# A change to a kernel

A Trainium2 kernel in raw Bass. Each change is traced through the code before it is run; then its result is given, and at the end why.

## The inputs

From the reference program:

~~~python
D_MODEL = 2048
BATCH = 1
SEQ = 256
DEPTH = 1
N_META = 16
NORM_EPS = 1e-6
L2_EPS = 1e-6
GDN_HEADS = 8
GDN_DK = 128
GDN_DV = 128
GDN_CONV = 4
GDN_CHUNK = 64
MLA_HEADS = 8
MLA_Q_LORA = 768
MLA_KV_LORA = 512
MLA_D_NOPE = 128
MLA_D_ROPE = 64
MLA_DV = 128
ROPE_THETA = 10000.0
ATTN_BLOCK = 128
RWKV_HEADS = 16
RWKV_N = 64
RWKV_W = RWKV_HEADS * RWKV_N
RWKV_DECAY_LORA = 64
RWKV_A_LORA = 64
RWKV_G_LORA = 160
RWKV_LN_EPS = 64e-5
RWKV_IN = 3 * RWKV_W + RWKV_DECAY_LORA + RWKV_A_LORA + RWKV_G_LORA
N_BRANCH = 3
BRANCH_W = 1024
N_GROUPS = 4
EXPERTS_PER_GROUP = 8
N_EXPERTS = N_GROUPS * EXPERTS_PER_GROUP
TOP_K = 2
D_EXPERT = 512
MOE_BLOCK = 128
GDN_QK = GDN_HEADS * GDN_DK
GDN_VW = GDN_HEADS * GDN_DV
IN_SPLITS = (GDN_QK, GDN_QK, GDN_VW, GDN_VW, GDN_HEADS, GDN_HEADS,
             MLA_Q_LORA, MLA_KV_LORA, MLA_D_ROPE, RWKV_IN, N_BRANCH * D_MODEL)
D_IN = sum(IN_SPLITS)
kernel_name = 'hybrid_gdn_mla_rwkv7_hmoe'
F32 = jnp.float32
~~~

The reference program's inputs, by name, type and shape:

~~~text
x: float32 [1, 256, 2048]
meta_tokens: float32 [16, 2048]
norm_mix: float32 [1, 2048]
w_in: float32 [1, 2048, 14960]
gdn_conv: float32 [1, 4, 3072]
gdn_a_log: float32 [1, 8]
gdn_dt_bias: float32 [1, 8]
gdn_norm: float32 [1, 128]
mla_q_norm: float32 [1, 768]
mla_w_q_up: float32 [1, 768, 1536]
mla_kv_norm: float32 [1, 512]
mla_w_kv_up: float32 [1, 512, 2048]
rwkv_mu: float32 [1, 3360]
rwkv_w0: float32 [1, 1024]
rwkv_w2: float32 [1, 64, 1024]
rwkv_a0: float32 [1, 1024]
rwkv_a2: float32 [1, 64, 1024]
rwkv_g2: float32 [1, 160, 1024]
rwkv_k_k: float32 [1, 1024]
rwkv_k_a: float32 [1, 1024]
rwkv_r_k: float32 [1, 16, 64]
rwkv_ln_w: float32 [1, 1024]
rwkv_ln_b: float32 [1, 1024]
w_branch: float32 [1, 3, 1024, 2048]
w_out: float32 [1, 2048, 2048]
norm_ffn: float32 [1, 2048]
w_router_group: float32 [1, 2048, 4]
b_router_group: float32 [1, 4]
w_router_expert: float32 [1, 2048, 32]
b_router_expert: float32 [1, 32]
w_exp_gate: float32 [1, 32, 2048, 512]
w_exp_up: float32 [1, 32, 2048, 512]
w_exp_down: float32 [1, 32, 512, 2048]
norm_final: float32 [2048]
~~~

## The kernel

This version passes the check below. Parts that the changes do not touch are left out, as marked.

~~~python
from contextlib import ExitStack
import numpy as np
import concourse.bass as bass
from concourse import mybir
ALU = mybir.AluOpType
ACT = mybir.ActivationFunctionType
AX = mybir.AxisListType
F32 = mybir.dt.float32
I32 = mybir.dt.int32
U32 = mybir.dt.uint32
ds = bass.ds
D, SEQ, META = 2048, 256, 16
# ... lines 13 to 17 left out
KT = D // 128
# ... lines 19 to 26 left out
NE, NG, EPG, DE = 32, 4, 8, 512
CAP = 64
# ... lines 29 to 49 left out
def constants():
# ... lines 51 to 66 left out
    lt = (p % 32)[:, None] < q[None]
# ... lines 68 to 86 left out
    put("iota8", np.tile(np.arange(8)[None], (128, 1)))
    put("iota32", np.tile(np.arange(32)[None], (128, 1)))
# ... lines 89 to 116 left out
N_MERGE = 86
N_OUT = N_MERGE + 72
M_SMALL, M_QKV, M_QUP, M_KVUP, M_Z, M_RKV, M_LORA = 0, 15, 39, 55, 75, 83, 107
M_MERGE = 131
M_OUT = M_MERGE + 96
def uses_with(n):
    if n < N_QUP:
        return n + 1
    if n < N_KVUP:
        return M_QUP + 2 * (n - N_QUP) + 2
    if n < N_Z:
        return M_KVUP + 5 * (n - N_KVUP) + 5
    if n < N_LORA:
        return M_Z + n - N_Z + 1
    if n < N_MERGE:
        return M_LORA + (16 if n == N_LORA else 24)
    if n < N_OUT:
        pair, what = divmod(n - N_MERGE, 3)
        return M_MERGE + 4 * pair + (4, 1, 3)[what]
    return M_OUT + 2 * ((n - N_OUT) // 2) + 2
BRANCHES = (1, 0, 2)
def program(nc, x, meta, par, con, w_in, w_q_up, w_kv_up, w2, a2, g2, w_branch, w_out,
# ... lines 139 to 146 left out
    with ExitStack() as ctx:
        def sem(name):
            return ctx.enter_context(nc.semaphore(name))
        arena = ctx.enter_context(nc.sbuf_tensor("arena", [128, 53200], F32))
        psum = [ctx.enter_context(nc.psum_tensor(f"bank{i}", [128, 512], F32)) for i in range(8)]
        place = [0]
        def view(at, *shape):
            n = int(np.prod(shape))
            a = arena[:, at:at + n]
            if len(shape) == 2:
                a = a.rearrange("p (a b) -> p a b", a=shape[0])
            if len(shape) == 3:
                a = a.rearrange("p (a b c) -> p a b c", a=shape[0], b=shape[1])
            if len(shape) == 4:
                a = a.rearrange("p (a b c d) -> p a b c d", a=shape[0], b=shape[1], c=shape[2])
            return a
# ... lines 163 to 169 left out
        def con_(name, rows=128):
            return CONST[0:rows, CON.at[name]:CON.at[name] + CON.width[name]]
        def par_(name, j=0, rows=128):
            return PARAM[0:rows, PAR.at[name] + j:PAR.at[name] + j + 1]
        ident = con_("ident")
        stats = new(400)
        A_RING = place[0]
        ring = new(4, 2048)
# ... lines 178 to 182 left out
        W0 = place[0]
# ... lines 184 to 231 left out
        wld = [sem(f"weights_loaded{i}") for i in range(4)]
        pdone = sem("products_done")
# ... lines 234 to 281 left out
        def pe_gdn(pe):
# ... lines 283 to 323 left out
            def tokens(c):
                if c:
                    pe.wait_ge(k_tc, c)
                for a in range(2):
                    for h in range(8):
                        at = 256 * a + 128 * (h // 4)
                        mm = pe.matmul(psum[4][32 * (h % 4):32 * (h % 4) + 32, at:at + 128], QK[:, 1 + a, h, C * c:C * c + C],
                                       ident, start=True, stop=True, tile_position=(0, 32 * (h % 4)))
# ... lines 332 to 382 left out
        def act_gdn(act):
# ... lines 384 to 411 left out
            for i in range(17):
# ... lines 413 to 416 left out
                if i:
# ... lines 418 to 420 left out
                    act.activation(RN[:, (i - 1) % 2, :], psum[4 + (i - 1) % 2][:, 0:TP], ACT.Sqrt, bias=con_("eps")).then_inc(l_rt, 1)
# ... lines 422 to 426 left out
            def keep(c):
# ... lines 428 to 431 left out
                for q in range(GQ):
                    act.activation(KD[:, c % 2, q, :], psum[4][:, 128 * q:128 * q + 128], ACT.Copy,
                                   scale=grow(3)[:, 2 * c + q:2 * c + q + 1])
                    act.activation(VB[:, c % 2, q, :], psum[4][:, 256 + 128 * q:384 + 128 * q], ACT.Copy,
                                   scale=grow(0)[:, 2 * c + q:2 * c + q + 1])
                act.drain().then_inc(k_tc, 1)
            keep(0)
            for c in range(NC):
# ... lines 440 to 444 left out
                act.activation(VN.rearrange("p a b -> p (a b)"), psum[6][:, 0:256], ACT.Copy).then_inc(k_vc, 1)
                if c:
                    if c > 1:
                        act.wait_ge(k_oo, c - 1)
                    for q in range(GQ):
                        act.activation(O1[:, q, :], psum[5][:, 256 + 128 * q:384 + 128 * q], ACT.Copy,
                                       scale=grow(5)[:, 2 * c + q:2 * c + q + 1])
# ... lines 452 to 458 left out
            act.activation(stats[:, 40:56], stats[:, 24:40], ACT.Sqrt, scale=1.0 / 128, bias=con_("eps")).then_inc(k_nr, 1)
# ... lines 460 to 477 left out
        def v_gdn(v):
# ... lines 479 to 497 left out
            v.tensor_tensor(GU2, g4.broadcast_to([128, n, C]), con_("m_gt").unsqueeze(1).broadcast_to([128, n, C]), ALU.mult).then_inc(b_g, 1)
# ... lines 499 to 600 left out
        H2 = view(A_RING + 8192, 2, D)
# ... lines 602 to 611 left out
        r_yn, r_yt, r_v1, r_v2, r_y = sem("y_normed"), sem("y_turned"), sem("y_variance"), sem("y_root"), sem("rwkv_output")
        mg_in, mg_done = sem("merge_inputs"), sem("merged")
        xh, h2s = sem("residual_loaded"), sem("residual_added")
# ... lines 615 to 621 left out
        def sp_rest(sp, load):
            load(N_LORA, w2, ring[0:64, N_LORA % 4, 0:BR])
            sp.dma_start(ring[64:128, N_LORA % 4, 0:BR], a2).then_inc(wld[N_LORA % 4], 16)
# ... lines 625 to 627 left out
            def merge_loads(turn, s):
                b = BRANCHES[turn]
                wb = w_branch[b].rearrange("(k p) n -> p k n", p=128)
                for pair in range(4):
# ... lines 632 to 634 left out
                    for j in range(2):
                        load_w(n + 1 + j, win[:, :, IN0_GATE + D * b + at + 128 * j:IN0_GATE + D * b + at + 128 * (j + 1)], 16, 128)
            def load_w(n, src, k, width):
                load(n, src, ring[:, n % 4, :].rearrange("p (k n) -> p k n", k=k))
# ... lines 639 to 654 stand in the diff
        def pe_rest(pe):
            pe.wait_ge(r_lr, 1)
            n = N_LORA
            pe.wait_ge(wld[n % 4], 16 * (n // 4 + 1) + 16)
            m = M_LORA
            for p, rows in ((slice(0, 64), 0), (slice(64, 128), 64)):
                for j in range(8):
                    pe.wait_ge(pev, m - 1)
                    pe.matmul(psum[m % 2][:, 0:T], ring[p, n % 4, 128 * j:128 * (j + 1)], LR[p, 0, PAD:TP],
                              start=True, stop=True, tile_position=(rows, 0)).then_inc(pdone, 1)
# ... lines 665 to 766 left out
            for g in range(2):
                for c in range(4 * g, 4 * g + 4):
                    for h in range(RH):
                        mm = pe.matmul(psum[4 + 2 * g + (h % 4) // 2][half(h), 128 * (c % 4) + 32 * (h // 4):128 * (c % 4) + 32 * (h // 4) + 32],
                                       YD[quad(h), 4 * c + h // 4, :], ident[quad(h), quad(h)], start=True, stop=True,
                                       tile_position=(32 * (h % 4), 64 * (h % 2)))
                mm.then_inc(r_yt, 1)
            pe.wait_ge(r_y, 1)
# ... lines 775 to 780 stand in the diff
                weights1(pe, n + 1)
                w = ring[:, n % 4:n % 4 + 2, :].rearrange("p s (k n) -> p (s k) n", k=8)
                for a in range(2):
                    m = M_OUT + 2 * p + a
                    if m < M_OUT + 2:
                        pe.wait_ge(pev, m - 1)
                    else:
                        pe.wait_ge(h2s, m - 1 - M_OUT)
# ... lines 789 to 794 stand in the diff
        def weights1(eng, n):
            eng.wait_ge(wld[n % 4], 16 * (n // 4 + 1) + (16 if n % 4 == N_LORA % 4 else 0))
        def merge_block(pe, u):
# ... lines 798 to 806 left out
            wb = ring[:, n % 4, :].rearrange("p (k n) -> p k n", k=8)
            dense(pe, m + 1, [(128, SEQ, wb[:, k, 128 * j:128 * (j + 1)], Y[:, b, k, :], k == 0, k == 7) for k in range(8)])
        def merge_evac(act, u):
            m = M_MERGE + 2 * u
            if u >= 2:
# ... lines 812 to 817 stand in the diff
            act.activation(LR[:, 1, PAD:TP], LR[:, 1, PAD:TP], ACT.Sigmoid)
            act.activation(LR[0:32, 2, PAD:TP], LR[0:32, 2, PAD:TP], ACT.Sigmoid)
# ... lines 820 to 822 left out
            for dst, bias in ((SG, "w0"), (RA, "a0")):
# ... lines 824 to 831 left out
            for i in range(8):
                act.wait_ge(r_kss, i + 1)
                act.activation(T3[:, i, :], psum[4 + i % 2][:, 0:TP], ACT.Sqrt, bias=con_("eps")).then_inc(r_krt, 1)
# ... lines 835 to 855 left out
            for c in range(NC):
# ... lines 857 to 859 left out
                act.activation(SR.rearrange("p a b -> p (a b)"), psum[6][:, 0:256], ACT.Copy).then_inc(r_sr, 1)
# ... lines 861 to 864 left out
                act.activation(SK.rearrange("p a b -> p (a b)"), psum[6][:, 256:512], ACT.Copy).then_inc(r_ss, 1)
                if FILL2[c] is not None:
                    merge_evac(act, FILL2[c])
                if c:
                    act.wait_ge(r_yp, c)
                    act.activation(YO[:, c - 1].rearrange("p a b -> p (a b)"), psum[2][:, 0:256], ACT.Copy).then_inc(r_yo, 1)
                if c + 1 < NC:
                    keep(c + 1)
            act.wait_ge(r_v1, 1)
# ... lines 874 to 879 stand in the diff
        def bc(name, n, j=0):
            at = PAR.at[name] + j
            return PARAM[:, at:at + 8].unsqueeze(2).broadcast_to([128, 8, n])
        def v_rest(v):
# ... lines 884 to 930 left out
            for c in range(NC):
                v.wait_ge(r_a, c + 1)
                v.tensor_tensor(AM4[:, c], psum[4 + c % 2][:, :].rearrange("p (q n) -> p q n", q=4),
                                con_("m4").unsqueeze(1).broadcast_to([128, 4, 128]), ALU.mult).then_inc(r_am, 1)
# ... lines 935 to 970 left out
            for g in range(2):
                v.wait_ge(r_yt, g + 1)
                for j in range(2):
                    src = psum[4 + 2 * g + j][:, :].rearrange("p (c q t) -> p q c t", c=4, q=4)
                    dst = YT[:, j:8:2, 128 * g:128 * g + 128].rearrange("p q (c t) -> p q c t", c=4)
                    w = PARAM[:, PAR.at["ln_w"] + j:PAR.at["ln_w"] + 8:2].unsqueeze(2).unsqueeze(3).broadcast_to([128, 4, 4, C])
# ... lines 977 to 980 left out
            v.tensor_tensor(YT, YT, BON, ALU.add)
            v.drain()
            v.tensor_tensor(BON, YT, RG, ALU.mult)
            v.drain().then_inc(r_y, 1)
            v.drain()
            v.sem_inc(e_used, 2)
            v.wait_ge(xh, 16)
            for p in range(8):
                for a in range(2):
                    m = M_OUT + 2 * p + a
                    v.wait_ge(pdone, m + 1)
                    h = H2[:, a, 256 * p:256 * (p + 1)]
                    v.tensor_tensor(h, h, psum[m % 2][:, 0:256], ALU.add).then_inc(h2s, 1)
# ... lines 994 to 996 left out
        def pool_rest(pool):
            pool.wait_ge(k_yd, 4)
            for turn in range(3):
                for j in range(16):
# ... lines 1001 to 1019 left out
                    else:
# ... lines 1021 to 1037 stand in the diff
        I8 = view(A_RS + 140, 2, 8).bitcast(U32)
        F8 = view(A_RS + 156, 2, 4)
        GH_ = view(A_RS + 164, 2, 4)
        E8 = view(A_RS + 172, 2, 8)
        O01 = view(A_RS + 188, 2, 2, NE)
        OS = view(A_RS + 316, 2, NE)
        RKM = view(A_RS + 380, 2, NE + 1)
        VALS = view(A_RS + 446, 2, NE + 1, 3)
        WT = view(A_RS + 644, 2, 2)
        RC = view(A_RS + 648, 8)
        RI = view(A_RS + 656, 4).bitcast(I32)
# ... lines 1049 to 1055 stand in the diff
        SL = view(A_RING + 2048, 256)
        AA = view(A_RING + 2304, 256)
        ATT = view(A_RING + 2560, 2, 128)
# ... lines 1059 to 1071 stand in the diff
        x_t, x_gt, x_sl, x_a, x_tt, x_at = (sem("rows_turned"), sem("rows_turned_kept"), sem("silu_done"), sem("hidden_done"),
                                            sem("hidden_turned"), sem("hidden_turned_kept"))
# ... lines 1074 to 1094 stand in the diff
                            c = 3 * j + part
                            sp.wait_ge(e_used, (r * (NE // 4) + i) * 12 + (c + 1))
                            slot = (c + 1) % 4
                            if part < 2:
                                dst = ering[:, slot, :].rearrange("p (a j n) -> p a j n", a=2, j=8)
                                for a, w in enumerate((e_gate, e_up)):
                                    src = w[ds(i * 4 + j, 1), 1024 * part:1024 * (part + 1), :].rearrange("e (p j) n -> p (e j) n", j=8)
                                    sp.dma_start(dst[:, a], src).then_inc(eld[slot], 16)
                            else:
                                dst = ering[:, slot, :].rearrange("p (k n) -> p k n", k=4)
# ... lines 1105 to 1113 stand in the diff
            sp.wait_ge(z_st, 32)
# ... lines 1115 to 1143 stand in the diff
                at = r * (NE + 1) + n
                pe.wait_ge(x_sel, at + 1)
                pe.wait_ge(x_ig, at + 1)
                for a in range(2):
                    mm = pe.matmul(psum[6][:, 0:3], SEL[:, buf, a, :], VALS[:, a, ds(n, 1), :] if not isinstance(n, int) else VALS[:, a, n, :],
                                   start=a == 0, stop=a == 1)
                mm.then_inc(x_idx, 1)
            def turn(r, n, buf):
                at = r * (NE + 1) + n
                pe.wait_ge(x_g, at * 16 + 16)
                pe.wait_ge(x_gt, at + 1)
# ... lines 1155 to 1161 stand in the diff
                    for j in range(4):
                        b = j % 2
                        at = r * NE + i * 4 + j
                        numbers(r, i * 4 + (j + 1), 1 - b)
                        pe.wait_ge(x_gt, r * (NE + 1) + i * 4 + (j + 2))
                        pe.wait_ge(x_a, at + 1)
                        for h in range(2):
                            c = 3 * j + h
                            pe.wait_ge(eld[(c + 1) % 4], ((r * (NE // 4) + i) * 3 + (c // 4 + 1)) * 32)
# ... lines 1171 to 1176 left out
                            mm.then_inc(e_used, 1)
# ... lines 1178 to 1187 left out
                        pe.wait_ge(eld[(c + 1) % 4], ((r * (NE // 4) + i) * 3 + (c // 4 + 1)) * 32)
                        w = ering[:, (c + 1) % 4, :].rearrange("p (k n) -> p k n", k=4)
                        for q in range(2):
                            for k in range(4):
                                for m in range(2):
                                    mm = pe.matmul(psum[4 + q][64 * m:64 * m + 64, :], ATT[:, k % 2, 64 * (k // 2):64 * (k // 2) + 64],
# ... lines 1194 to 1214 stand in the diff
                at = r * (NE + 1) + n
                act.wait_ge(x_t, at + 2)
                act.wait_ge(e_used, (r * NE + n) * 3 + 1)
# ... lines 1218 to 1224 stand in the diff
                        b = j % 2
                        at = r * NE + i * 4 + j
                        act.wait_ge(e_used, at * 3 + 6)
                        act.wait_ge(x_a, at + 1)
                        act.activation(SL, psum[2 + b][:, 0:256], ACT.Silu).then_inc(x_sl, 1)
                        keep(r, i * 4 + (j + 1), 1 - b)
# ... lines 1231 to 1315 stand in the diff
                at = r * (NE + 1) + n
                for a in range(2):
                    rank = RKM[:, a, n:n + 1] if isinstance(n, int) else RKM[:, a, ds(n, 1)]
                    v.tensor_scalar(SEL[:, buf, a, :], con_("slot"), rank, None, ALU.is_equal)
# ... lines 1320 to 1327 left out
                done = r * NE if isinstance(n, int) else r * NE + n - 1
                v.drain()
# ... lines 1330 to 1337 stand in the diff
                        at = r * NE + i * 4 + j
                        select(r, i * 4 + (j + 1), 1 - b)
# ... lines 1340 to 1343 left out
                        v.wait_ge(e_used, at * 3 + 4)
                        v.tensor_copy(ATT.rearrange("p a b -> p (a b)"), psum[7][:, 0:256]).then_inc(x_at, 1)
                        v.wait_ge(e_used, at * 3 + 7)
                        v.wait_ge(x_sd, at + 1)
                        v.tensor_copy(YS[:, 0:512], psum[4][:, :]).then_inc(x_y1, 1)
# ... lines 1349 to 1373 stand in the diff
                at = r * (NE + 1) + n
                pool.wait_ge(x_ig, at + 2)
# ... lines 1376 to 1382 stand in the diff
                        b = j % 2
                        at = r * NE + i * 4 + j
                        gather(r, i * 4 + (j + 1), 1 - b)
                        pool.wait_ge(x_y1, at + 2)
                        pool.wait_ge(x_y2, at + 2)
                        pool.sem_inc(x_go, 1)
# ... lines 1389 to 1394 stand in the diff
        @block.sync
        def _(sp):
            sp.dma_start(CONST, con).then_inc(ld, 16)
            sp.dma_start(PARAM, par).then_inc(ld, 16)
            sp.dma_start(XM[0:META], meta).then_inc(ld, 16)
            sp.dma_start(XT, x.rearrange("(a p) d -> p a d", a=2)).then_inc(ld, 16)
            win = w_in.rearrange("(k p) n -> p k n", p=128)
            def load(n, src, dst=None, turn=0, need=None):
                if n >= 4:
                    sp.wait_ge(pdone, (uses_with(n - 4) if need is None else need) + 4 * turn)
                sp.dma_start(ring[:, n % 4, :].rearrange("p (k n) -> p k n", k=src.shape[1]) if dst is None else dst,
                             src).then_inc(wld[n % 4], 16)
# ... lines 1407 to 1439 left out
        def dense(pe, m, products, turn=0):
# ... lines 1441 to 1444 left out
            mm.then_inc(pdone, 1)
            return mm
        def weights(eng, n, turn=0):
            eng.wait_ge(wld[n % 4], 16 * (n // 4 + 1) + 16 * turn)
# ... lines 1449 to 1454 left out
        def _(pe):
# ... lines 1456 to 1465 left out
            pe.wait_ge(ht_ready, KT)
# ... lines 1467 to 1471 left out
            for i in range(10):
                pe.wait_ge(s_csq, i + 1)
                b = psum[6 if i < 6 else 7]
                pe.matmul(b[:, 0:T], con_("ones"), SQ[:, i % 2, 0:T], start=i in (0, 6), stop=i in (5, 9)).then_inc(s_csqf, 1)
# ... lines 1476 to 1501 left out
            for i in range(17):
# ... lines 1503 to 1513 left out
                if i >= 1:
# ... lines 1515 to 1521 left out
                    pe.transpose(psum[6][0:META, 256:384], PX[:, i_ % 2, 0:META], ident).then_inc(a_pt, 1)
# ... lines 1523 to 1537 left out
        def evac(act, m, dst, func=ACT.Copy, rows=128, cols=T, turn=0, **kw):
            act.wait_ge(pdone, m + 1 + 4 * turn)
            act.activation(dst, psum[m % 2][0:rows, 0:cols], func, **kw).then_inc(pev, 1)
        @block.scalar
        def _(act):
# ... lines 1543 to 1548 left out
            act.activation(XJ[0:META, :], XM[0:META, :], ACT.Square, accum_out=stats[0:META, 2:3]).then_inc(sq0, 1)
            act.drain()
            act.activation(stats[:, 4:7], stats[:, 0:3], ACT.Sqrt, scale=1.0 / D, bias=con_("eps")).then_inc(rt0, 1)
            for k in range(KT):
                act.wait_ge(ht_t, k + 1)
                act.activation(HT[:, k, :], psum[4 + k % 4][:, 0:T], ACT.Copy, scale=par_("norm_mix", k)).then_inc(ht_ready, 1)
# ... lines 1555 to 1560 left out
            for i in range(10):
                if i >= 2:
                    act.wait_ge(s_csqf, i - 1)
                act.activation(SQ[:, i % 2, 0:T], CQKV[:, i, :], ACT.Square).then_inc(s_csq, 1)
# ... lines 1565 to 1569 left out
            act.activation(RN[:, 0, 0:T], psum[6][:, 0:T], ACT.Sqrt, scale=1.0 / QL, bias=con_("eps")).then_inc(s_crt, 1)
            act.activation(RN[:, 1, 0:T], psum[7][:, 0:T], ACT.Sqrt, scale=1.0 / KVL, bias=con_("eps")).then_inc(s_crt, 1)
# ... lines 1572 to 1582 left out
            for i in range(17):
                if i < 16:
# ... lines 1585 to 1588 left out
                    act.activation(PX[:, i % 2, 0:nk], SS[:, i % 2, 0:nk], ACT.Exp, bias=stats[:, 10 + i % 2:11 + i % 2],
                                   accum_out=stats[:, 12 + i % 2:13 + i % 2]).then_inc(a_ex, 1)
                    if i % 2:
                        evac(act, M_Z + i // 2, ZR[:, i // 2, :], cols=SEQ)
                if i >= 1:
# ... lines 1594 to 1602 left out
                    act.activation(Y[:, 1, h, 128 * a:128 * (a + 1)], psum[7][:, 0:128], ACT.Copy).then_inc(a_oc, 1)
# ... lines 1604 to 1724 left out
~~~

## The check

Each version is built for the chip and then run in the instruction-level simulator with its race detector on. The run must end, and the outputs must be finite and agree with the reference within bounds. A version can fail by a data race, a semaphore race, a deadlock, NaN or inf, wrong values, a read of memory that it has not written, or a refusal by the build. The simulator fills memory that was never written with NaN and refuses most reads of bytes that still belong to an earlier tile. The race detector takes semaphore waits and drains, with what follows from them, as order. Queue order serves between TensorE's matmuls and transposes, except in the row-tile case below; on another engine it does not order a compute instruction's write after an earlier compute instruction's read, whatever the distance. It also counts as data races, when nothing orders them, two engines on one PSUM bank and 32-partition quadrant, reads included; two matmuls from different row tiles of one tiling mode into one bank and quadrant; and two Pool instructions in which different Q7 cores both read or both write the same 16 partitions, the cores being counted from each operand's start partition. A wait on an engine's compute instruction covers its earlier compute instructions. Most reads of SBUF or PSUM bytes last written under another tensor's name are refused, padding included.

## Change 1, to the kernel above

~~~diff
--- before.py
+++ after.py
@@ -639,16 +639,6 @@
             for turn in range(3):
                 for s in range(2):
                     merge_loads(turn, s)
-            wo = w_out.rearrange("(k p) n -> p k n", p=128)
-            for p in range(8):
-                n = N_OUT + 2 * p
-                sp.wait_ge(pdone, uses_with(n - 3))
-                for a in range(2):
-                    sp.dma_start(ring[:, (n + a) % 4, :].rearrange("p (k n) -> p k n", k=8),
-                                 wo[:, 8 * a:8 * a + 8, 256 * p:256 * (p + 1)]).then_inc(wld[(n + a) % 4], 16)
-                if p == 0:
-                    sp.wait_ge(pdone, M_OUT)
-                    sp.dma_start(H2, x.rearrange("(a p) d -> p a d", a=2)).then_inc(xh, 16)
             if STOP == "mix":
                 return
             sp_moe(sp)
@@ -775,6 +765,23 @@
             for u in range(32, 48):
                 merge_block(pe, u)
             pe.wait_ge(mg_done, 48)
+            def turn_sum(p):
+                pe.wait_ge(f_pn, p + 1)
+                if p >= 2:
+                    pe.wait_ge(f_tc, p - 1)
+                for k in range(2):
+                    for a in range(2):
+                        mm = pe.transpose(psum[4 + p % 2][:, 256 * k + 128 * a:256 * k + 128 * a + 128],
+                                          HN[:, a, 256 * p + 128 * k:256 * p + 128 * k + 128], ident)
+                mm.then_inc(f_t, 1)
+            def logits(p):
+                pe.wait_ge(f_tc, p + 1)
+                for a in range(2):
+                    for k in range(2):
+                        mm = pe.matmul(psum[6 + a][:, 0:36], HNT[:, p % 2, k, 128 * a:128 * (a + 1)], WR[:, 2 * p + k, :],
+                                       start=p == 0 and k == 0, stop=p == 7 and k == 1)
+                mm.then_inc(f_lg, 1)
+            pe.wait_ge(f_ld, 80)
             for p in range(8):
                 n = N_OUT + 2 * p
                 weights1(pe, n)
@@ -789,6 +796,13 @@
                     for k in range(KT):
                         mm = pe.matmul(psum[m % 2][:, 0:256], MG[:, k, 128 * a:128 * (a + 1)], w[:, k, :], start=k == 0, stop=k == KT - 1)
                     mm.then_inc(pdone, 1)
+                if p >= 1:
+                    turn_sum(p - 1)
+                if p >= 2:
+                    logits(p - 2)
+            turn_sum(7)
+            logits(6)
+            logits(7)
             if STOP == "mix":
                 return
             pe_moe(pe)
@@ -812,6 +826,13 @@
                 act.wait_ge(mg_done, u - 1)
             evac(act, m, GB[:, u % 2, :], ACT.Sigmoid, cols=SEQ)
             evac(act, m + 1, BB[:, u % 2, :], cols=SEQ)
+        def out_load(act, p):
+            n = N_OUT + 2 * p
+            act.wait_ge(pdone, uses_with(n - 3))
+            for a in range(2):
+                act.dma_start(ring[:, (n + a) % 4, :].rearrange("p (k n) -> p k n", k=8),
+                              w_out.rearrange("(k p) n -> p k n", p=128)[:, 8 * a:8 * a + 8, 256 * p:256 * (p + 1)]
+                              ).then_inc(wld[(n + a) % 4], 16)
         def act_rest(act):
             act.wait_ge(s_lr, 1)
             act.activation(LR[0:64, 0, PAD:TP], LR[0:64, 0, PAD:TP], ACT.Tanh)
@@ -874,6 +895,28 @@
             act.activation(stats[:, 96:128], stats[:, 96:128], ACT.Sqrt, scale=1.0 / 64, bias=con_("rln_eps")).then_inc(r_v2, 1)
             for u in range(32, 48):
                 merge_evac(act, u)
+                if u == 32:
+                    act.wait_ge(r_y, 1)
+                    act.dma_start(FN, norm_ffn.broadcast_to([128, D])).then_inc(f_ld, 16)
+                    act.dma_start(WR[:, :, 0:NG], w_rg.rearrange("(k p) n -> p k n", p=128)).then_inc(f_ld, 16)
+                    act.dma_start(WR[:, :, NG:36], w_re.rearrange("(k p) n -> p k n", p=128)).then_inc(f_ld, 16)
+                    act.dma_start(RB[:, 0:NG], b_rg.broadcast_to([128, NG])).then_inc(f_ld, 16)
+                    act.dma_start(RB[:, NG:36], b_re.broadcast_to([128, NE])).then_inc(f_ld, 16)
+            out_load(act, 0)
+            act.dma_start(H2, x.rearrange("(a p) d -> p a d", a=2)).then_inc(xh, 16)
+            out_load(act, 1)
+            for p in range(8):
+                act.wait_ge(h2s, 2 * p + 2)
+                if p < 6:
+                    out_load(act, p + 2)
+                for a in range(2):
+                    act.activation(psum[2 + a][:, 0:256], H2[:, a, 256 * p:256 * (p + 1)], ACT.Square,
+                                   accum_out=stats[:, 144 + 8 * a + p:145 + 8 * a + p])
+                act.drain().then_inc(f_sq, 1)
+                act.wait_ge(f_t, p + 1)
+                if p >= 2:
+                    act.wait_ge(f_lg, p - 1)
+                act.activation(HNT[:, p % 2], psum[4 + p % 2][:, :].rearrange("p (k t) -> p k t", k=2), ACT.Copy).then_inc(f_tc, 1)
             if STOP == "mix":
                 return
             act_moe(act)
@@ -1021,17 +1064,24 @@
                         pool.tensor_tensor(BB[:, u % 2, :], GB[:, u % 2, :], BB[:, u % 2, :], ALU.mult)
                         pool.drain()
                         pool.tensor_tensor(dst, dst, BB[:, u % 2, :], ALU.add).then_inc(mg_done, 1)
+            pool.drain()
+            pool.sem_inc(e_used, 1)
+            pool.wait_ge(f_ld, 80)
+            for p in range(8):
+                pool.wait_ge(h2s, 2 * p + 2)
+                c = slice(256 * p, 256 * (p + 1))
+                pool.tensor_tensor(HN[:, :, c], H2[:, :, c], FN[:, c].unsqueeze(1).broadcast_to([128, 2, 256]), ALU.mult).then_inc(f_pn, 1)
             if STOP == "mix":
                 return
             pool_moe(pool)
         hn_d = dram("normed_tokens", [2 * SEQ, D // 2])
         y_d = dram("expert_rows", [2 * (2 * SEQ + CAP), D // 2])
         HN = view(A_RING + 8192 + 4096, 2, D)
-        HNT = view(A_RING, KT, SEQ)
-        FN = view(A_RING + 4096, D)
-        WR = view(A_RING + 6144, KT, 36)
+        HNT = view(A_RING + 8192 + 8192, 2, 2, SEQ)
+        FN = view(W0, D)
+        WR = view(W0 + D, KT, 36)
+        RB = view(W0 + D + 36 * KT, 36)
         A_RS = A_RING + 6720
-        RB = view(A_RS, 36)
         LG = view(A_RS + 36, 2, 36)
         G8 = view(A_RS + 108, 2, 8)
         M8 = view(A_RS + 124, 2, 8)
@@ -1049,7 +1099,8 @@
         IF_ = view(A_RS + 660, 4)
         IG = view(A_RS + 664, 2, 2).bitcast(I32)
         SEL = view(A_RS + 668, 2, 2, 128)
-        assert A_RS + 668 + 512 <= A_RING + 8192
+        GE = view(A_RS + 1180, 2, NG, EPG)
+        assert A_RS + 1180 + 64 <= A_RING + 8192
         XG = view(A_RING + 8192 + 4096, 2, 1024)
         YS = view(A_RING + 8192 + 4096 + 2048, 1024)
         XGT = view(A_RING, 2, 8, 128)
@@ -1059,13 +1110,14 @@
         A_E = 53200 - 4 * 8192
         ering = view(A_E, 4, 8192)
         YA = view(A_E, 2, 2, D)
-        NF = view(A_E + 8192, D)
-        OUT = view(A_E + 8192 + 2048, 2, D)
-        OJ = view(A_E + 8192 + 2048 + 4096, D)
+        NF = view(A_RING + 4096, D)
+        OUT = view(A_E + 8192, 2, D)
+        OJ = view(A_E + 8192 + 4096, 2, D)
+        assert W0 + D + 17 * 36 <= A_E + 8192
         eld = [sem(f"expert_weights_loaded{i}") for i in range(4)]
         e_used = sem("expert_slots_free")
         f_sq, f_rt, f_hn, f_ld = sem("ffn_squares"), sem("ffn_roots"), sem("ffn_normed"), sem("router_loaded")
-        f_st = sem("normed_stored")
+        f_st, f_pn, f_sr, f_rc = sem("normed_stored"), sem("sum_times_norm"), sem("squares_summed"), sem("ffn_reciprocals")
         f_t, f_tc, f_lg = sem("ffn_turned"), sem("ffn_turned_kept"), sem("logits")
         f_l, f_ex, f_oh, f_rk, f_rd = sem("gate_inputs"), sem("gate_exps"), sem("chosen"), sem("ranks"), sem("rounds_known")
         x_sel, x_idx, x_ig, x_g = sem("rows_selected"), sem("row_numbers"), sem("row_indices"), sem("rows_gathered")
@@ -1074,21 +1126,14 @@
         x_sd = sem("result_rows_in_memory")
         x_go = sem("indirect_dma_issued")
         x_y1, x_y2, x_s, x_end = sem("result_kept_low"), sem("result_kept_high"), sem("result_scattered"), sem("rounds_done")
-        z_ld, z_sq, z_rt, z_out, z_st = sem("results_loaded"), sem("final_squares"), sem("final_roots"), sem("final_normed"), sem("stored")
+        z_nf, z_sm = sem("final_norm_loaded"), sem("results_added")
+        z_ld = [sem(f"results_loaded{a}") for a in range(2)]
+        z_rt, z_out, z_st = sem("final_roots"), sem("final_normed"), sem("stored")
         def rounds(eng):
             eng.wait_ge(f_rd, 1)
             return eng.value_load(RI[0:1, 0:1], min_val=1, max_val=SEQ // CAP)
         def sp_moe(sp):
-            sp.wait_ge(pdone, M_OUT + 16)
-            sp.dma_start(FN, norm_ffn.broadcast_to([128, D])).then_inc(f_ld, 16)
-            sp.dma_start(WR[:, :, 0:NG], w_rg.rearrange("(k p) n -> p k n", p=128)).then_inc(f_ld, 16)
-            sp.dma_start(WR[:, :, NG:36], w_re.rearrange("(k p) n -> p k n", p=128)).then_inc(f_ld, 16)
-            sp.dma_start(RB[:, 0:NG], b_rg.broadcast_to([128, NG])).then_inc(f_ld, 16)
-            sp.dma_start(RB[:, NG:36], b_re.broadcast_to([128, NE])).then_inc(f_ld, 16)
-            sp.wait_ge(f_hn, 1)
-            sp.dma_start(hn_d.rearrange("(a p h) n -> p a (h n)", a=2, p=128), HN).then_inc(f_st, 16)
-            n_rounds = rounds(sp)
-            with sp.Fori(0, n_rounds) as r:
+            def one_round(r):
                 with sp.Fori(0, NE // 4) as i:
                     for j in range(4):
                         for part in range(3):
@@ -1105,9 +1150,12 @@
                                 src = e_down[ds(i * 4 + j, 1), :, :].rearrange("e (k p) n -> p (e k) n", p=128)
                                 for a in range(2):
                                     sp.dma_start(dst[:, 2 * a:2 * a + 2], src[:, 2 * a:2 * a + 2]).then_inc(eld[slot], 16)
+            one_round(0)
+            with sp.Fori(1, rounds(sp)) as r:
+                one_round(r)
             sp.wait_ge(x_end, 1)
-            sp.dma_start(YA, y_d[0:4 * SEQ].rearrange("(a p k h) n -> p a k (h n)", a=2, p=128, k=2)).then_inc(z_ld, 16)
-            sp.dma_start(NF, norm_final.broadcast_to([128, D])).then_inc(z_ld, 16)
+            for a in range(2):
+                sp.dma_start(YA[:, a], y_d[0:4 * SEQ].rearrange("(a p k h) n -> p a k (h n)", a=2, p=128, k=2)[:, a]).then_inc(z_ld[a], 16)
             for a in range(2):
                 sp.wait_ge(z_out, a + 1)
                 sp.dma_start(out[128 * a:128 * (a + 1)], OUT[:, a]).then_inc(z_st, 16)
@@ -1115,29 +1163,12 @@
         def pe_moe(pe):
             pe.drain()
             pe.sem_inc(e_used, 1)
-            pe.wait_ge(f_hn, 1)
-            for k in range(KT):
-                if k >= 4:
-                    pe.wait_ge(f_tc, k - 3)
-                else:
-                    pe.wait_ge(h2s, 16)
-                for a in range(2):
-                    mm = pe.transpose(psum[k % 4][:, 128 * a:128 * (a + 1)], HN[:, a, 128 * k:128 * (k + 1)], ident)
-                mm.then_inc(f_t, 1)
-            pe.wait_ge(f_tc, KT)
-            pe.wait_ge(f_ld, 80)
-            for a in range(2):
-                for k in range(KT):
-                    mm = pe.matmul(psum[6][:, 64 * a:64 * a + 36], HNT[:, k, 128 * a:128 * (a + 1)], WR[:, k, :],
-                                   start=k == 0, stop=k == KT - 1)
-            mm.then_inc(f_lg, 1)
             pe.wait_ge(f_oh, 1)
-            pe.matmul(psum[7][:, 0:32], con_("lt"), OS[:, 0], start=True, stop=True)
-            pe.matmul(psum[7][:, 32:64], con_("ones"), OS[:, 0], start=True, stop=False)
-            pe.matmul(psum[7][:, 32:64], con_("lt"), OS[:, 1], start=False, stop=True)
-            pe.matmul(psum[7][:, 64:96], con_("ones"), OS[:, 0], start=True, stop=False)
-            pe.matmul(psum[7][:, 64:96], con_("ones"), OS[:, 1], start=False, stop=True).then_inc(f_rk, 1)
-            n_rounds = rounds(pe)
+            pe.matmul(psum[5][:, 0:32], con_("lt"), OS[:, 0], start=True, stop=True)
+            pe.matmul(psum[5][:, 32:64], con_("ones"), OS[:, 0], start=True, stop=False)
+            pe.matmul(psum[5][:, 32:64], con_("lt"), OS[:, 1], start=False, stop=True)
+            pe.matmul(psum[5][:, 64:96], con_("ones"), OS[:, 0], start=True, stop=False)
+            pe.matmul(psum[5][:, 64:96], con_("ones"), OS[:, 1], start=False, stop=True).then_inc(f_rk, 1)
             for s, by in ((x_t, 1), (x_tt, 1)):
                 pe.sem_inc(s, by)
             def numbers(r, n, buf):
@@ -1155,7 +1186,7 @@
                 for j in range(8):
                     mm = pe.transpose(psum[j // 4][:, 128 * (j % 4):128 * (j % 4) + 128], XG[:, buf, j:1024:8], ident)
                 mm.then_inc(x_t, 1)
-            with pe.Fori(0, n_rounds) as r:
+            def one_round(r):
                 numbers(r, 0, 0)
                 turn(r, 0, 0)
                 with pe.Fori(0, NE // 4) as i:
@@ -1194,21 +1225,24 @@
                                                    w[:, k, 1024 * m + 512 * q:1024 * m + 512 * (q + 1)], start=k == 0, stop=k == 3,
                                                    tile_position=(0, 64 * m), skip_group_check=True)
                         mm.then_inc(e_used, 1)
+            one_round(0)
+            with pe.Fori(1, rounds(pe)) as r:
+                one_round(r)
         def act_moe(act):
-            act.wait_ge(h2s, 16)
+            act.wait_ge(f_sr, 1)
+            act.activation(stats[:, 132:134], stats[:, 130:132], ACT.Sqrt, scale=1.0 / D, bias=con_("eps")).then_inc(f_rt, 1)
+            act.wait_ge(f_rc, 1)
+            act.wait_ge(f_t, 8)
             for a in range(2):
-                act.activation(HN[:, a, :], H2[:, a, :], ACT.Square, accum_out=stats[:, 130 + a:131 + a])
-            act.drain()
-            act.activation(stats[:, 132:134], stats[:, 130:132], ACT.Sqrt, scale=1.0 / D, bias=con_("eps")).then_inc(f_rt, 1)
-            for k in range(KT):
-                act.wait_ge(f_t, k + 1)
-                act.activation(HNT[:, k, :], psum[k % 4][:, 0:SEQ], ACT.Copy).then_inc(f_tc, 1)
+                act.activation(HN[:, a, :], HN[:, a, :], ACT.Copy, scale=stats[:, 132 + a:133 + a])
+                act.drain()
+                act.dma_start(hn_d.rearrange("(a p h) n -> p a (h n)", a=2, p=128)[:, a], HN[:, a]).then_inc(f_st, 16)
+            act.dma_start(NF, norm_final.broadcast_to([128, D])).then_inc(z_nf, 16)
             act.wait_ge(f_l, 1)
             for a in range(2):
                 act.activation(GH_[:, a, :], LG[:, a, 0:NG], ACT.Exp, bias=F8[:, a, 1:2], accum_out=F8[:, a, 2:3])
                 act.activation(F8[:, a, 3:4], F8[:, a, 3:4], ACT.Exp)
             act.drain().then_inc(f_ex, 1)
-            n_rounds = rounds(act)
             for s, by in ((x_gt, 1), (x_y2, 1),):
                 act.sem_inc(s, by)
             def keep(r, n, buf):
@@ -1218,7 +1252,7 @@
                 for a in range(2):
                     act.activation(XGT[:, buf, 4 * a:4 * a + 4, :].rearrange("p a b -> p (a b)"), psum[a][:, :], ACT.Copy)
                 act.drain().then_inc(x_gt, 1)
-            with act.Fori(0, n_rounds) as r:
+            def one_round(r):
                 keep(r, 0, 0)
                 with act.Fori(0, NE // 4) as i:
                     for j in range(4):
@@ -1231,85 +1265,91 @@
                         act.wait_ge(e_used, at * 3 + 7)
                         act.wait_ge(x_sd, at + 1)
                         act.activation(YS[:, 512:1024], psum[5][:, :], ACT.Copy).then_inc(x_y2, 1)
-            act.wait_ge(z_sq, 1)
-            act.activation(stats[:, 142:144], stats[:, 140:142], ACT.Sqrt, scale=1.0 / D, bias=con_("eps")).then_inc(z_rt, 1)
+            one_round(0)
+            with act.Fori(1, rounds(act)) as r:
+                one_round(r)
+            for a in range(2):
+                act.wait_ge(z_sm, a + 1)
+                act.activation(OJ[:, a, :], OUT[:, a, :], ACT.Square, accum_out=stats[:, 140 + a:141 + a])
+                act.drain()
+                act.activation(stats[:, 142 + a:143 + a], stats[:, 140 + a:141 + a], ACT.Sqrt, scale=1.0 / D, bias=con_("eps")).then_inc(z_rt, 1)
         def v_moe(v):
+            v.memset(G8, -3e38)
+            v.memset(RKM, -1e4)
+            v.memset(VALS, 1.0)
+            v.wait_ge(f_sq, 8)
+            v.tensor_reduce(stats[:, 130:132].unsqueeze(2), stats[:, 144:160].rearrange("p (a n) -> p a n", a=2), AX.X, ALU.add)
+            v.drain().then_inc(f_sr, 1)
             v.wait_ge(f_rt, 1)
             v.reciprocal(stats[:, 132:134], stats[:, 132:134])
-            v.wait_ge(f_ld, 80)
-            v.drain()
+            v.drain().then_inc(f_rc, 1)
+            v.wait_ge(f_lg, 8)
             for a in range(2):
-                v.scalar_tensor_tensor(HN[:, a, :], H2[:, a, :], stats[:, 132 + a:133 + a], FN, ALU.mult, ALU.mult)
-            v.drain().then_inc(f_hn, 1)
-            v.memset(G8, -3e38)
-            v.wait_ge(f_lg, 1)
-            v.tensor_tensor(LG, psum[6][:, 0:128].rearrange("p (a n) -> p a n", a=2)[:, :, 0:36],
-                            RB.unsqueeze(1).broadcast_to([128, 2, 36]), ALU.add)
+                v.scalar_tensor_tensor(LG[:, a, :], psum[6 + a][:, 0:36], stats[:, 132 + a:133 + a], RB, ALU.mult, ALU.add)
             v.drain()
             v.tensor_copy(G8[:, :, 0:NG], LG[:, :, 0:NG])
             v.drain()
             for a in range(2):
                 v.max(M8[:, a, :], G8[:, a, :])
+            v.drain()
+            for a in range(2):
+                v.max_index(I8[:, a, :], M8[:, a, :], G8[:, a, :])
+            v.tensor_scalar(F8[:, :, 1:2], M8[:, :, 0:1], -1.0, None, ALU.mult)
+            v.drain()
+            v.tensor_copy(F8[:, :, 0:1], I8[:, :, 0:1])
+            v.drain()
+            v.tensor_tensor(GH_, con_("iota8")[:, 0:NG].unsqueeze(1).broadcast_to([128, 2, NG]),
+                            F8[:, :, 0:1].broadcast_to([128, 2, NG]), ALU.is_equal)
+            v.drain()
+            v.tensor_tensor(GE, LG[:, :, NG:36].rearrange("p a (g e) -> p a g e", g=NG),
+                            GH_.unsqueeze(3).broadcast_to([128, 2, NG, EPG]), ALU.mult)
+            v.drain()
+            v.tensor_reduce(E8.unsqueeze(3), GE.rearrange("p a g e -> p a e g"), AX.X, ALU.add)
+            v.drain()
+            for a in range(2):
+                v.max(M8[:, a, :], E8[:, a, :])
+            v.drain()
+            for a in range(2):
+                v.max_index(I8[:, a, :], M8[:, a, :], E8[:, a, :])
+            v.tensor_tensor(F8[:, :, 3:4], M8[:, :, 1:2], M8[:, :, 0:1], ALU.subtract)
+            v.tensor_scalar(F8[:, :, 0:1], F8[:, :, 0:1], float(EPG), None, ALU.mult)
+            v.drain()
+            v.tensor_copy(G8[:, :, 0:2], I8[:, :, 0:2])
+            v.drain()
+            v.tensor_tensor(G8[:, :, 0:2], G8[:, :, 0:2], F8[:, :, 0:1].broadcast_to([128, 2, 2]), ALU.add)
+            v.drain()
+            v.tensor_tensor(O01, con_("iota32").unsqueeze(1).unsqueeze(1).broadcast_to([128, 2, 2, NE]),
+                            G8[:, :, 0:2].unsqueeze(3).broadcast_to([128, 2, 2, NE]), ALU.is_equal)
+            v.drain()
+            v.tensor_tensor(OS, O01[:, :, 0, :], O01[:, :, 1, :], ALU.add)
+            v.drain().then_inc(f_oh, 1)
+            v.nop().then_inc(f_l, 1)
+            tok = con_("tok2").unsqueeze(2).broadcast_to([128, 2, NE])
+            v.tensor_copy(VALS[:, :, 0:NE, 0], tok)
+            v.scalar_tensor_tensor(VALS[:, :, 0:NE, 1], tok, 2.0, O01[:, :, 1, :], ALU.mult, ALU.add)
+            v.wait_ge(f_rk, 1)
+            v.scalar_tensor_tensor(RKM[:, :, 0:NE], OS, 1e4, psum[5][:, 0:64].rearrange("p (a n) -> p a n", a=2), ALU.mult, ALU.add)
+            v.drain()
+            v.tensor_scalar(RKM[:, :, 0:NE], RKM[:, :, 0:NE], -1e4, None, ALU.add)
+            v.drain()
+            def after_routing():
+                v.wait_ge(f_ex, 1)
+                v.tensor_scalar(F8[:, :, 0:1], F8[:, :, 3:4], 1.0, None, ALU.add)
                 v.drain()
-                v.max_index(I8[:, a, :], M8[:, a, :], G8[:, a, :])
-                v.tensor_scalar(F8[:, a, 1:2], M8[:, a, 0:1], -1.0, None, ALU.mult)
+                v.tensor_tensor(F8[:, :, 0:1], F8[:, :, 0:1], F8[:, :, 2:3], ALU.mult)
                 v.drain()
-                v.tensor_copy(F8[:, a, 0:1], I8[:, a, 0:1])
+                v.reciprocal(WT[:, :, 0:1], F8[:, :, 0:1])
                 v.drain()
-                v.tensor_scalar(GH_[:, a, :], con_("iota8")[:, 0:NG], F8[:, a, 0:1], None, ALU.is_equal)
+                v.tensor_tensor(WT[:, :, 1:2], WT[:, :, 0:1], F8[:, :, 3:4], ALU.mult)
+                v.tensor_reduce(RC[:, 0:1], psum[5][:, 64:96], AX.X, ALU.max)
                 v.drain()
-                v.tensor_scalar(E8[:, a, :], LG[:, a, NG:NG + 8], GH_[:, a, 0:1], None, ALU.mult)
-                for g in range(1, NG):
+                v.tensor_scalar(RC[:, 1:2], RC[:, 0:1], float(CAP), 1.0, ALU.is_gt, ALU.add)
+                for t in range(2, SEQ // CAP):
                     v.drain()
-                    v.scalar_tensor_tensor(E8[:, a, :], LG[:, a, NG + 8 * g:NG + 8 * g + 8], GH_[:, a, g:g + 1], E8[:, a, :], ALU.mult, ALU.add)
+                    v.scalar_tensor_tensor(RC[:, 1:2], RC[:, 0:1], float(t * CAP), RC[:, 1:2], ALU.is_gt, ALU.add)
                 v.drain()
-                v.max(M8[:, a, :], E8[:, a, :])
-                v.drain()
-                v.max_index(I8[:, a, :], M8[:, a, :], E8[:, a, :])
-                v.tensor_tensor(F8[:, a, 3:4], M8[:, a, 1:2], M8[:, a, 0:1], ALU.subtract)
-                v.drain()
-                v.tensor_copy(G8[:, a, 0:2], I8[:, a, 0:2])
-                v.drain()
-                v.tensor_scalar(F8[:, a, 0:1], F8[:, a, 0:1], float(EPG), None, ALU.mult)
-                v.drain()
-                v.tensor_scalar(G8[:, a, 0:2], G8[:, a, 0:2], F8[:, a, 0:1], None, ALU.add)
-                v.drain()
-                for c in range(2):
-                    v.tensor_scalar(O01[:, a, c, :], con_("iota32"), G8[:, a, c:c + 1], None, ALU.is_equal)
-                v.drain()
-                v.tensor_tensor(OS[:, a, :], O01[:, a, 0, :], O01[:, a, 1, :], ALU.add)
-            v.drain().then_inc(f_l, 1)
-            v.nop().then_inc(f_oh, 1)
-            v.memset(RKM, -1e4)
-            v.memset(VALS, 1.0)
-            v.wait_ge(f_rk, 1)
-            v.wait_ge(f_ex, 1)
-            v.drain()
-            for a in range(2):
-                tok = con_("tok2")[:, a:a + 1]
-                v.scalar_tensor_tensor(RKM[:, a, 0:NE], OS[:, a, :], 1e4, psum[7][:, 32 * a:32 * a + 32], ALU.mult, ALU.add)
-                v.tensor_scalar(VALS[:, a, 0:NE, 0], VALS[:, a, 0:NE, 0], tok, None, ALU.mult)
-                v.tensor_scalar(VALS[:, a, 0:NE, 1], O01[:, a, 1, :], tok, None, ALU.add)
-                v.drain()
-                v.tensor_scalar(VALS[:, a, 0:NE, 1], VALS[:, a, 0:NE, 1], tok, None, ALU.add)
-                v.tensor_scalar(RKM[:, a, 0:NE], RKM[:, a, 0:NE], -1e4, None, ALU.add)
-                v.tensor_scalar(F8[:, a, 0:1], F8[:, a, 3:4], 1.0, None, ALU.add)
-                v.drain()
-                v.tensor_tensor(F8[:, a, 0:1], F8[:, a, 0:1], F8[:, a, 2:3], ALU.mult)
-                v.drain()
-                v.reciprocal(WT[:, a, 0:1], F8[:, a, 0:1])
-                v.drain()
-                v.tensor_tensor(WT[:, a, 1:2], WT[:, a, 0:1], F8[:, a, 3:4], ALU.mult)
-            v.tensor_reduce(RC[:, 0:1], psum[7][:, 64:96], AX.X, ALU.max)
-            v.drain()
-            v.tensor_scalar(RC[:, 1:2], RC[:, 0:1], float(CAP), 1.0, ALU.is_gt, ALU.add)
-            for t in range(2, SEQ // CAP):
-                v.drain()
-                v.scalar_tensor_tensor(RC[:, 1:2], RC[:, 0:1], float(t * CAP), RC[:, 1:2], ALU.is_gt, ALU.add)
-            v.drain()
-            v.tensor_copy(RI[:, 0:1], RC[:, 1:2])
-            v.drain().then_inc(f_rd, 1)
-            n_rounds = rounds(v)
+                v.tensor_copy(RI[:, 0:1], RC[:, 1:2])
+                v.drain().then_inc(f_rd, 1)
             for s, by in ((x_ig, 1), (x_a, 1), (x_at, 1), (x_y1, 1),):
                 v.sem_inc(s, by)
             def select(r, n, buf):
@@ -1330,8 +1370,10 @@
                 v.wait_ge(x_sd, done + 1)
                 v.tensor_copy(IG[:, buf, :], IF_[:, 0:2])
                 v.drain().then_inc(x_ig, 1)
-            with v.Fori(0, n_rounds) as r:
+            def one_round(r):
                 select(r, 0, 0)
+                if isinstance(r, int):
+                    after_routing()
                 with v.Fori(0, NE // 4) as i:
                     for j in range(4):
                         b = j % 2
@@ -1349,25 +1391,23 @@
                 v.wait_ge(x_idx, r * (NE + 1) + (NE + 1))
                 v.tensor_scalar(RKM, RKM, -float(CAP), None, ALU.add)
                 v.drain()
-            v.wait_ge(z_ld, 32)
+            one_round(0)
+            with v.Fori(1, rounds(v)) as r:
+                one_round(r)
+            v.wait_ge(z_nf, 16)
             for a in range(2):
+                v.wait_ge(z_ld[a], 16)
                 v.scalar_tensor_tensor(OUT[:, a, :], YA[:, a, 0, :], WT[:, a, 0:1], H2[:, a, :], ALU.mult, ALU.add)
                 v.drain()
                 v.scalar_tensor_tensor(OUT[:, a, :], YA[:, a, 1, :], WT[:, a, 1:2], OUT[:, a, :], ALU.mult, ALU.add)
+                v.drain().then_inc(z_sm, 1)
+            for a in range(2):
+                v.wait_ge(z_rt, a + 1)
+                v.reciprocal(stats[:, 142 + a:143 + a], stats[:, 142 + a:143 + a])
                 v.drain()
-                v.tensor_tensor_reduce(OJ, OUT[:, a, :], OUT[:, a, :], 1.0, 0.0, ALU.mult, ALU.add, stats[:, 140 + a:141 + a])
-                v.drain()
-            v.nop().then_inc(z_sq, 1)
-            v.wait_ge(z_rt, 1)
-            v.reciprocal(stats[:, 142:144], stats[:, 142:144])
-            v.drain()
-            for a in range(2):
                 v.scalar_tensor_tensor(OUT[:, a, :], OUT[:, a, :], stats[:, 142 + a:143 + a], NF, ALU.mult, ALU.mult).then_inc(z_out, 1)
         def pool_moe(pool):
-            pool.drain()
-            pool.sem_inc(e_used, 1)
-            pool.wait_ge(f_st, 16)
-            n_rounds = rounds(pool)
+            pool.wait_ge(f_st, 32)
             for s, by in ((x_sd, 1),):
                 pool.sem_inc(s, by)
             def gather(r, n, buf):
@@ -1376,7 +1416,7 @@
                 pool.wait_ge(x_t, r * (NE + 1) + n if not isinstance(n, int) else r * (NE + 1) + 1)
                 pool.sem_inc(x_go, 1)
                 pool.indirect_dma_start(XG[:, buf, :], None, hn_d, bass.IndirectOffsetOnAxis(IG[:, buf, 0:1].bitcast(U32), 0)).then_inc(x_g, 16)
-            with pool.Fori(0, n_rounds) as r:
+            def one_round(r):
                 gather(r, 0, 0)
                 with pool.Fori(0, NE // 4) as i:
                     for j in range(4):
@@ -1389,6 +1429,9 @@
                         pool.indirect_dma_start(y_d, bass.IndirectOffsetOnAxis(IG[:, b, 1:2].bitcast(U32), 0), YS, None).then_inc(x_s, 16)
                         pool.wait_ge(x_s, at * 16 + 16)
                         pool.sem_inc(x_sd, 1)
+            one_round(0)
+            with pool.Fori(1, rounds(pool)) as r:
+                one_round(r)
             pool.sem_inc(x_end, 1)
         block = ctx.enter_context(nc.Block())
         STOP = program.stop
~~~

### Trace

1. The hunks in order.
- sp_rest loses the w_out loads and the H2 load.
- pe_rest gains turn_sum (banks 4/5, HN to f_t) and logits (banks 6/7, HNT, WR to f_lg) inside the out-projection loop.
- act_rest gains out_load, the f_ld loads after u == 32, the H2 load, squares into banks 2/3 with sums in stats 144:160, and HNT copies (f_tc).
- pool_rest gains HN = H2*FN (f_pn) and the e_used increment.
- Views: HNT at A_RING+16384, FN/WR/RB at W0, GE, NF at A_RING+4096, OUT/OJ in slots 1 and 2 of A_E.
- sp_moe, pe_moe, act_moe, v_moe and pool_moe peel round 0, move the rank products to bank 5, move hn_d and NF to act, and delay the round count.

2. Ring traffic. out_load(p) waits pdone >= uses_with(n-3), n = 158+2p. For p = 0, n-3 = 155: divmod(69,3) = (23,0), so M_MERGE+92+4 = 227 = M_OUT, all merge products. Slots 158%4 = 2 and 3. For p = 1, n-3 = 157: (23,2) gives 131+92+3 = 226, below M_OUT. Slots 0 and 1 are then reloaded. For p = 2, n-3 = 159 gives M_OUT+2, block 0 done. The old code had the same waits, and weights1 counts DMAs per slot, unaffected by the issuer. The last use of a slot before p = 0 is covered by 227.

3. Can act reach out_load(0)? It follows all 16 merge_evacs, and pe issues merge blocks 32 to 47 beforehand. pe then waits mg_done 48 and f_ld 80, both given by pool and by the loads at u == 32. In the loop, pe at p needs the slots of p (weights1(n+1) is the second slot of the same p). No cycle: h2s p needs pdone for block p; f_t p+1 needs turn_sum(p), which pe issues after block p+1; block p+1's load was issued before act's iteration p, and block p+2's at its start. At p = 2 act waits f_lg >= 1, and logits(0) runs at pe p = 2 after turn_sum(1); f_tc 1 was given at act p = 0. At act p = 7: f_t 8 from turn_sum(7), f_lg >= 6 from logits(5) at pe p = 7. logits(6) waits f_tc 7, from act p = 6, which needs f_t 7 (pe p = 7) and f_lg 5. turn_sum(7) waits f_tc >= 6 and f_pn 8. This closes.

4. PE's psum waits: m >= M_OUT+2 waits h2s m-1-M_OUT, so bank m%2's earlier add is finished. For m = M_OUT, M_OUT+1 it waits pev m-1. Pair p = 0 is covered.

5. Banks 2 and 3 as act's square output: is another user of them open? Bank 2 held r_yp output, copied by act into YO up to c-1; banks 4 to 7 held the YD turns, read by v before r_y. pe waited r_y before merge blocks 32 on. Bank 3's previous users stand in unseen lines, but act waits h2s, v having waited pdone, which covers pe's earlier instructions; v's own earlier reads come before h2s. The fp32 write from ScalarE is legal. Two engines on banks 2/3 in the loop: only act writes. Successive act writes of banks 2/3 are separated by act.drain. Banks 4/5: pe writes bank p%2 after f_tc p-1, the read of p-2. Act reads 4+p%2 after f_t p+1. While act reads bank 4, pe writes bank 5. Banks 6/7 are written only by pe. The first write at p = 0 clears; the group accumulates per bank, one group each, good.

6. Is the f_ld load into W0 safe? FN, WR, RB occupy W0 to W0+2660. At u == 32, act has waited r_y >= 1, v's final product drained. The W0 region's earlier contents were RWKV work tiles or merge data. Which arrays live at W0 is left out; MG, Y, GB, BB must remain live until merging ends. The lines are unseen, so no claim can be made about overlap. The old FN sat in the ring, which the ring loads would now overwrite, so a deliberate move. act's own copy reads there: r_y follows r_v2 root and YO through v's chain.

7. HN at A_RING+12288, 4096 wide; HNT at A_RING+16384, 1024 wide. H2 at A_RING+8192 up to +12288. pool writes HN after e_used and h2s 2p+2; v's YT etc. are drained before r_y. H2's load is issued by act after out_load(0)'s wait on all merge products. The old code had the same place, waiting M_OUT. Whether MG or Y lie under HN/HNT is not printed: ring ends A_RING+8192 = W0 minus lines 178–182's allocations. H2 starts A_RING+8192, so W0 is at or past that. W0 itself is place[0] after unseen allocations, and FN at W0 must not meet H2/HN/HNT, which span A_RING+8192 to +17408. If lines 178–182 allocate at least 9216 columns, the two are disjoint; the assert W0+2660 <= A_E+8192 = 28624 fits such a W0 up to 25964. HT is 16*272 = 4352, Y 3*8*256 = 6144, MG 16*256 = 4096: sum 14592, plausible. Not decided by printed lines.

8. The A_E ring: the assert permits FN/WR/RB into slot 0 of ering (A_E to A_E+8192 = 20432..28624). sp's first loads use slot (c+1)%4: c = 0 gives slot 1, c = 1 slot 2, c = 2 slot 3, c = 3 slot 0. The wait is e_used >= c+1. e_used gets 2 from v (end of v_rest chain), 1 from pool after mg_done work, 1 from pe after the logits: 4 in all.

9. Does the count identify who gave it? c = 0 waits e_used >= 1, c = 1 waits 2, c = 2 waits 3, c = 3 waits 4. v's `v.drain()` then `v.sem_inc(e_used, 2)` stand before the h2s loop; pool's +1 now comes before pool's HN loop; pe's last. The previous program had the same 4 total: v 2, pool 1, pe 1. Can slot 1's wait >= 1 be met by pool alone instead of v? pool reaches its drain after mg_done 48 work; v's inc needs r_y. Pool's inc happens after mg_done; merge u >= 32 comes after pe waited r_y, and mg_done 48 follows them. But v's inc follows one more drain after r_y, with no order to pool. So wait 1 could be met in either order on paper: a semaphore race only if the detector sees unordered increments meeting one wait.

10. Before the change pool's inc came at the start of pool_moe, after the same merge, so the pair v/pool had the same standing then. The pe inc was after h2s? pe_moe starts right after the out loop, pe's drain and inc, having waited h2s 13 or so, thus after v's inc. Pool versus pe: pool before required h2s? Not: its inc was after merging, pe waits mg_done 48, but pool's drain and inc come after mg_done. In the new code pe's inc follows logits(7), f_pn 8, which follows pool's inc: stronger. Count 4 requires all; slot 0 with WR is free only after pe drained its logits. RB, however, is read by v at the LG step after f_lg 8.

11. RB's reader against slot 0's load. RB lies at W0+2048+576 = W0+2624. Slot 0 ends A_E+8192. If W0+2624 falls inside slot 0, sp loads c = 3 after e_used 4, given by pe after `pe.drain()`, while v still has to read RB after f_lg 8, f_rc. Is W0+2624 >= A_E+8192 impossible? The assert says W0+D+17*36 <= A_E+8192, so RB ends at or before slot 0's end. c = 3 loads expert 1's gate/up part 0 with e_used >= 4; v's RB read waits f_sq, f_rt and f_lg. Nothing makes sp wait on v's RB read. So a race exists if W0+2660 > A_E = 20432, that is W0 > 17772.

12. Estimate W0. A_RING = CONST + PARAM + stats. HNT ends at A_RING+17408 and must be below A_E for ering anyway unless it is in slot 0 too. The assert's choice of A_E+8192 rather than A_E shows W0+2660 exceeds A_E. W0 is A_RING+8192 plus items in lines 178–182; with 14592 for HT, Y, MG, W0 = A_RING+22784 > 17772 whatever A_RING. If W0 were A_RING+8192, FN would coincide with H2, destroying values; hence W0 is at least A_RING+17408, and A_RING includes stats 400, ident 128, constants of several hundred: above 364, so W0 > 17772. RB lies at least partly within slot 0.

13. So is the load of c = 3 ordered after v's read of RB? c = 3, part 0 of expert 1: wait e_used >= (0)*12+4. Increments: v 2, pool 1, pe 1 before any expert product; the products add later. pe's 4th comes after drain, before f_oh. v's read `RB, ALU.mult, ALU.add` waits f_lg 8 from the same pe point, so both start together. Slot 0 covers W0+2624 fully if it is at or past A_E; with part<2 dst covers all 8192 columns. sp waits nothing of v later than its h2s loop. The sp queue's earlier loads c = 0..2 need only counts. No order exists.

14. FN in slot 0: read by pool, f_pn 8 before pe's inc: ordered. WR: read by pe, drained: ordered. NF at A_RING+4096 and GE at A_RS+1180 (A_RING+7900 to 7964): act loads NF after f_t 8, ring slots 2/3 read by block 7 (before f_t 8): closed. XGT spans A_RING to +2048, SL/AA/ATT below +2816, so NF to +6144 is clear. G8/RKM/VALS memsets come after v's h2s loop: the last pdone wait covers w reads. Closed.

15. OUT slot 1, OJ slot 2, YA slot 0 after x_end: v and act wait z_ld, z_sm. x_end follows pool's last scatter, after pe's products. Rank products on bank 5: pe waits f_oh, behind f_lg and f_tc 8 (logits(7)); after_routing reads psum[5] 64:96 while expert 0 can write bank 5 only after turn and v's later x_at: in order. f_l's drain precedes `v.nop()`. The RC read precedes x_y1 work.

16. Weighing: the one open access is slot 0's first load over RB, without a wait from sp on v's logits read. It rests on W0, inferred from the views and the assert rather than printed. Timing may let v read first, but the detector asks for order. A data race is forecast; other places closed.

Verdict before the run: it fails with a data race (chance of passing: 30 in 100).

### Result

The version failed with a semaphore race.

~~~text
SemaphoreRace: Pool (I-11288) increments semaphore 206:expert_slots_free from 2 to 3 and is not ordered after SP (I-11592)'s wait for it >= 1, which can be met by DVE (I-10516) (incremented it to 2) and also by this update: on hardware the wait may pass after either.
~~~

## Trying a fix

Step 9 has it: DVE's 2 can meet SP's wait >= 1, Pool's 2 to 3 is unordered, and the removed f_hn and f_rd waits ordered DVE first. SP must first require 3, covering merging too. Step 13's RB race needs PE's increment after f_oh.

~~~diff
--- before.py
+++ after.py
@@ -1151,4 +1151,5 @@
                                 for a in range(2):
                                     sp.dma_start(dst[:, 2 * a:2 * a + 2], src[:, 2 * a:2 * a + 2]).then_inc(eld[slot], 16)
+            sp.wait_ge(e_used, 3)
             one_round(0)
             with sp.Fori(1, rounds(sp)) as r:
@@ -1162,7 +1163,7 @@
             sp.wait_ge(z_st, 32)
         def pe_moe(pe):
+            pe.wait_ge(f_oh, 1)
             pe.drain()
             pe.sem_inc(e_used, 1)
-            pe.wait_ge(f_oh, 1)
             pe.matmul(psum[5][:, 0:32], con_("lt"), OS[:, 0], start=True, stop=True)
             pe.matmul(psum[5][:, 32:64], con_("ones"), OS[:, 0], start=True, stop=False)
~~~

A count of 3 needs both the vector engine's 2 and Pool's 1, because PE's increment follows both through h2s and f_pn. The waits for 1, 2 and 3 are then already met. f_oh follows the drained read of RB, so slot 0 loads after it. Nothing before f_oh needs the fourth credit, so no cycle appears. The main risk is unprinted placement: MG or another tile still read by PE may lie in slots 1 to 3. Chance of passing: 66 in 100.

The patched version passed the check.

The run confirms that the two hunks together pass (not run on a chip); none tested the `RB` hunk alone, and its race rests on an inferred `W0`. "removed f_hn and f_rd waits" is half false: `rounds(sp)` was moved behind `one_round(0)`. The patch removes the reported race but adds order: expert slots 1 and 2 now wait for Pool's merging. So "SP must first require 3" is too strong: `pool.wait_ge(e_used, 2)` before Pool's increment would put it after DVE's, which the waits for 1 and 2 count, and keep that overlap. That was not run, and whether a tile of the merging still lies in slots 1 and 2 then rests on lines left out.

## Why change 1 failed

The rule behind the message: an increment that a `>=` wait did not count, but that can also meet it, alone or with others, in place of the increments that it counted, must come after the wait or after those increments.

Before the change SP first passed `sp.wait_ge(f_hn, 1)` and `rounds(sp)`, which waits `f_rd`. That follows DVE's +2 and PE's +1, so 3 was certain and only the wait for 4 was still open, for Pool alone.

On a chip it likely does no harm: Pool's increment also comes after `r_y`, through the merge products that PE issues behind that wait, and the wait for 2 still needs DVE. Pool's own wait lines are not printed; not run.

The trace in hindsight. Step 10 went wrong. Step 9 had already found that "wait 1 could be met in either order on paper" and named a semaphore race, on the condition that the detector sees unordered increments meeting one wait. Step 10 closed it because "the pair v/pool had the same standing then", without asking where SP stood, and step 16's "other places closed" repeats that. Its "count 4 requires all" says nothing of the waits for 1, 2 and 3.

Step 10's "h2s 13 or so" is 14. Step 14 has block 7 reading ring slots 2 and 3; n = 172 gives slots 0 and 1, and slots 2 and 3 belong to block 6. Its closing stands. Steps 1 and 15 put OJ in slot 2 of the expert ring; `OJ = view(A_E + 8192 + 4096, 2, D)` fills the second half of slot 1, behind OUT. The order that step 15 gives for it does not depend on the slot.

The RB race of steps 11 to 13 is likely real, but no run showed it; W0 is inferred, not printed. The patched version would close it, since PE's increment now follows `f_oh`.

To carry over. When a change moves a counting wait earlier or removes a wait before it, list which increments from different engines were certain to have come before it. Then check, for each count that is waited for, that every increment that the wait does not count, but that can also meet it, alone or with others, in place of those that it counts, is ordered after the wait or after the increments that it counts, unless increments already certain before the wait suffice for that count.
